# A change to a kernel

A Trainium2 kernel in raw Bass. Each change is traced through the code before it is run; then its result is given, and at the end why.

## The inputs

From the reference program:

~~~python
D_MODEL = 2048
BATCH = 1
SEQ = 256
DEPTH = 1
DEC_BATCH = 8
DEC_SEQ = 4
PAST_LEN = 2048
PAGE_SIZE = 128
N_META = 16
D_CONV = D_MODEL
CONV_W = 3
GLA_HEADS = 4
GLA_DK = D_MODEL // 2 // GLA_HEADS
GLA_DV = D_MODEL // GLA_HEADS
GLA_HK = GLA_HEADS * GLA_DK
GLA_HV = GLA_HEADS * GLA_DV
GATE_RANK = 16
GATE_NORM = 16.0
CHUNK = 64
D_FF = 4 * D_MODEL
ALPHA = (2 * DEPTH) ** 0.25
BETA = (8 * DEPTH) ** -0.25
EPS = 1e-5
SPLITS = (D_CONV, D_CONV, D_CONV, GLA_HK, GLA_HK, GLA_HV, GLA_HV, GATE_RANK, D_MODEL, D_MODEL)
D_IN_PROJ = D_CONV * 3 + GLA_HK * 2 + GLA_HV * 2 + GATE_RANK + D_MODEL * 2
kernel_name = 'gated_conv_gla_hybrid_step'
_drawn_inputs = setup_inputs
def setup_inputs(seed: int = 0) -> dict:
    key = jax.random.key(seed)
    ks = jax.random.split(key, 20)
    f32 = jnp.float32
    n = lambda k, shape, s: jax.random.normal(k, shape, f32) * s
    return {
        'x_prompt': n(ks[0], (BATCH, SEQ, D_MODEL), 1.0),
        'x_sample': n(ks[1], (DEC_BATCH, DEC_SEQ, D_MODEL), 1.0),
        'state_conv': n(ks[2], (DEPTH, DEC_BATCH, CONV_W - 1, D_CONV), 1.0),
        'state_gla': n(ks[3], (DEPTH, DEC_BATCH, GLA_HEADS, GLA_DK, GLA_DV), 1.0),
        'meta': n(ks[4], (N_META, D_MODEL), 1.0),
        'ln_in_w': 1.0 + n(ks[5], (D_MODEL,), 0.02),
        'ln_in_b': n(ks[6], (D_MODEL,), 0.02),
        'w_in': n(ks[7], (DEPTH, D_MODEL, D_IN_PROJ), D_MODEL ** -0.5),
        'conv_w': n(ks[8], (DEPTH, CONV_W, D_CONV), CONV_W ** -0.5),
        'w_a2': n(ks[9], (DEPTH, GATE_RANK, GLA_HK), GATE_RANK ** -0.5),
        'b_a2': n(ks[10], (DEPTH, GLA_HK), 0.1),
        'gn_w': 1.0 + n(ks[11], (DEPTH, GLA_DV), 0.02),
        'w_o': n(ks[12], (DEPTH, D_MODEL, D_MODEL), BETA * D_MODEL ** -0.5),
        'ln1_w': 1.0 + n(ks[13], (DEPTH, D_MODEL), 0.02),
        'ln1_b': n(ks[14], (DEPTH, D_MODEL), 0.02),
        'w1': n(ks[15], (DEPTH, D_MODEL, D_FF), D_MODEL ** -0.5),
        'w2': n(ks[16], (DEPTH, D_FF, D_MODEL), BETA * D_FF ** -0.5),
        'ln2_w': 1.0 + n(ks[17], (DEPTH, D_MODEL), 0.02),
        'ln2_b': n(ks[18], (DEPTH, D_MODEL), 0.02),
    }
def setup_inputs(seed=0):
    import zlib
    import numpy as np
    out = dict(_drawn_inputs(seed))
    spreads = {}
    factors = {'gn_w': 8.0, 'ln1_b': 2.674, 'ln2_w': 2.819, 'ln2_b': 2.841}
    for name, (base, spread) in spreads.items():
        noise = np.random.default_rng([zlib.crc32(name.encode()), seed]).standard_normal(out[name].shape)
        drawn = base * np.exp(spread * noise) if base else spread * noise
        out[name] = __import__('jax').numpy.asarray(drawn.astype(out[name].dtype))
    for name, factor in factors.items():
        out[name] = (out[name] * factor).astype(out[name].dtype)
    return out
~~~

## The kernel

This version passes the check below. Parts that the changes do not touch are left out, as marked.

~~~python
from contextlib import ExitStack
import concourse.bass as bass
from concourse import mybir
F32 = mybir.dt.float32
F32R = mybir.dt.float32r
BF16 = mybir.dt.bfloat16
ALU = mybir.AluOpType
ACT = mybir.ActivationFunctionType
AX_X = mybir.AxisListType.X
P = 128
D = 2048
KT = D // P
META, SEQ = 16, 256
NSEQ, DSEQ = 8, 4
DEC = NSEQ * DSEQ
PROMPT = META + SEQ
T = PROMPT + DEC
N = T - META
HEADS, DK, DV = 4, 256, 512
DT = DK // P
RANK = 16
FF = 4 * D
# ... lines 23 to 26 left out
NB = GW // P
UK = 2
UNITS = KT // UK
SLOTS = 4
HG = 8
# ... lines 32 to 34 left out
TT = 96
NTT = N // TT
FB = FF // D
# ... lines 38 to 40 left out
P_INW, P_INB, P_LW, P_LB, P_BA, P_GN, P_CW = 0, 16, 32, 48, 64, 72, 76
P_ALL = P_CW + CW * KT
LEVELS = [1, 2, 4, 8, 16, 32, 64]
USES = [
# ... lines 45 to 49 left out
BEFORE = [7, 6, 5, 1]
# ... lines 51 to 61 left out
QW = Q_LO + 48
def build(nc, x_prompt, x_sample, state_conv, state_gla, meta, ln_in_w, ln_in_b, w_in, conv_w,
# ... lines 64 to 66 left out
    with ExitStack() as ctx:
        scope = [ctx]
        def sb(name, shape, dt=F32):
            return scope[-1].enter_context(nc.sbuf_tensor(name, shape, dt))
        def sem(name):
            return ctx.enter_context(nc.semaphore(name))
# ... lines 73 to 75 left out
        x_hi = sb("x_hi", [P, KT, T], F32R)
        x_lo = sb("x_lo", [P, KT, T], F32R)
        mix = sb("mix", [P, KT, N])
        ident = sb("ident", [P, P])
        ones = sb("ones", [P, P])
        params = sb("params", [P, P_ALL])
# ... lines 82 to 88 left out
        stage = sb("stage", [P, NB, N])
# ... lines 90 to 99 left out
        def phase(alloc):
            with ExitStack() as inner:
                scope.append(inner)
                got = alloc()
                scope.pop()
            return got
# ... lines 106 to 123 left out
        hb = phase(head_buffers)
# ... lines 125 to 130 left out
        def state_parts():
            return sb("s_hi", [P, 2, DT, DV], F32R), sb("s_lo", [P, 2, DT, DV], F32R)
        def o2_parts():
            return sb("o2_low", [48, DV]), sb("o2_sum", [48, DV])
        def tail_buffers():
# ... lines 136 to 147 stand in the diff
        gbank = [ctx.enter_context(nc.psum_tensor(f"gbank{n}", [P, 512], F32)) for n in range(4)]
        raw_landed = [sem(f"raw_landed{s}") for s in range(SLOTS)]
        k_landed = [sem(f"k_landed{s}") for s in range(SLOTS)]
        hi_ready = sem("hi_ready")
        lo_ready = sem("lo_ready")
        units_used = sem("units_used")
        bank_full = sem("bank_full")
        bank_free = [sem(f"bank_free{n}") for n in range(NB)]
        g_full = [sem(f"g_full{n}") for n in range(4)]
        g_free = [sem(f"g_free{n}") for n in range(4)]
# ... lines 158 to 178 left out
        dve_step = sem("dve_step")
# ... lines 180 to 215 left out
        m_ready = sem("m_ready")
        tail_stored = sem("tail_stored")
        fhi_ready = sem("fhi_ready")
        f_ready = sem("f_ready")
        x_staged = sem("x_staged")
# ... lines 221 to 226 stand in the diff
        acc_ready = sem("acc_ready")
        sq2_ready = sem("sq2_ready")
        row_scaled = sem("row_scaled")
        rows_seen = sem("rows_seen")
        ln_split = sem("ln_split")
# ... lines 232 to 240 left out
        def banks_full(g, n):
            return NB * g + n + 1
        def bank_frees(g):
            return g + 2
# ... lines 245 to 254 left out
        G_END = [BEFORE[k] + len(USES[k]) * HEADS for k in range(4)]
        WO_G, FF_G = HG * HEADS, HG * HEADS + NB
        LAST_B = FB - 1
        def w1_group(b, j):
            return FF_G + 2 * NB * b + j
# ... lines 260 to 262 left out
        def alone(engine):
            engine.sem_inc(waits_alone, 1)
        PIECES = [(t, slice(q * GW, (q + 1) * GW)) for q in range(D // GW) for t in range(NTT)]
        shift_bank = [*bank, *gbank[0:3]]
        def split_hi(act, g, i, with_k=None):
            s = i % SLOTS
            act.wait_ge(raw_landed[s], landed(g, i))
            if with_k is not None:
                act.wait_ge(k_landed[s], 16 * (2 * with_k + 1 + i // SLOTS))
            if i >= SLOTS:
                act.wait_ge(units_used, (UNITS - 1) * g + i - SLOTS + 1)
            elif not (isinstance(g, int) and g == 0):
                if i < SLOTS - 1:
                    act.wait_ge(units_used, (UNITS - 1) * (g - 1) + i + SLOTS + 1)
                else:
                    act.wait_ge(bank_full, banks_full(g - 1, NB - 1))
            nc.scalar.activation(w_hi[:, s, :, :], raw[:, s, :, :], ACT.Copy).then_inc(hi_ready, 1)
        def split_lo(dve, g, i):
            s = i % SLOTS
            dve.wait_ge(hi_ready, UNITS * g + i + 1)
            nc.vector.tensor_tensor(w_lo[:, s, :, :], raw[:, s, :, :], w_hi[:, s, :, :].bitcast(F32),
                                    ALU.subtract).then_inc(lo_ready, 1)
        def dense_group(pe, g, a_hi, a_lo, cols, operand=None, between=None, after=None, second=None):
            for i in range(UNITS):
                s = i % SLOTS
                pe.wait_ge(lo_ready, SLOTS + UNITS * g + i + 1)
                if operand is not None:
                    pe.wait_ge(*operand(i))
                for n in range(NB):
                    if i == 0:
                        pe.wait_ge(bank_free[n], bank_frees(g - 1))
                    c0, c1 = cols[n]
                    out = bank[n][:, 0:c1 - c0]
                    for kk in range(UK):
                        kt = UK * i + kk
                        if kt == 1 and n == 0 and second is not None:
                            pe.wait_ge(*second)
                        wh, wl = w_hi[:, s, kk, n * P:(n + 1) * P], w_lo[:, s, kk, n * P:(n + 1) * P]
                        nc.tensor.matmul(out, wh, a_hi[:, kt, c0:c1], start=(kt == 0), stop=False)
                        nc.tensor.matmul(out, wh, a_lo[:, kt, c0:c1], start=False, stop=False)
                        last = nc.tensor.matmul(out, wl, a_hi[:, kt, c0:c1], start=False, stop=(kt == KT - 1))
                    if i == UNITS - 1:
                        last.then_inc(bank_full, 1)
                if i < UNITS - 1:
                    last.then_inc(units_used, 1)
                if i == SLOTS - 1 and between is not None:
# ... lines 309 to 324 stand in the diff
        def transpose(out, in_, rows):
            return nc.tensor.transpose(out, in_, ident[0:rows, 0:rows])
        def row_transposes(pe, first, g, free=None):
            for n in range(NB):
                pe.wait_ge(bank_free[n], bank_frees(g))
                for t in range(NTT):
                    if n == 0:
                        pe.wait_ge(*((g_free[t], first(t)) if free is None else free(t)))
                    last = transpose(gbank[t][0:TT, n * P:(n + 1) * P], stage[:, n, t * TT:(t + 1) * TT], P)
# ... lines 334 to 337 left out
        def _(sp):
            sp.dma_start(xrow[0:META, 2, :], x_prompt[0, 2 * P - META:SEQ, :]).then_inc(x_landed[2], 16)
            sp.dma_start(xrow[META:META + DEC, 2, :], x_sample.rearrange("a b d -> (a b) d")).then_inc(x_landed[2], 16)
            sp.dma_start(xrow[0:META, 0, :], meta).then_inc(x_landed[0], 16)
            sp.dma_start(xrow[META:P, 0, 0:D // 2], x_prompt[0, 0:P - META, 0:D // 2]).then_inc(x_landed[0], 16)
            sp.dma_start(xrow[META:P, 0, D // 2:D], x_prompt[0, 0:P - META, D // 2:D]).then_inc(x_half_landed[0], 16)
            sp.dma_start(xrow[:, 1, 0:D // 2], x_prompt[0, P - META:2 * P - META, 0:D // 2]).then_inc(x_landed[1], 16)
            sp.dma_start(xrow[:, 1, D // 2:D], x_prompt[0, P - META:2 * P - META, D // 2:D]).then_inc(x_half_landed[1], 16)
            for src, at, rows in [(ln_in_w, P_INW, 16), (ln_in_b, P_INB, 16), (ln1_w[0], P_LW, 16), (ln1_b[0], P_LB, 16),
                                  (b_a2[0], P_BA, 8), (gn_w[0], P_GN, 4)]:
                sp.dma_start(prow[at:at + rows, :], src.rearrange("(r c) -> r c", c=P)).then_inc(prow_landed, 16)
            sp.dma_start(prow[P_CW:P_ALL, :], conv_w[0].rearrange("w (r c) -> (w r) c", c=P)).then_inc(prow_landed, 16)
            sp.dma_start(wa1[:, :, :], w_in[:, WA:WA + P].rearrange("(k p) c -> p k c", p=P)).then_inc(wa1_landed, 16)
            def load_unit(u, slot, src):
                sp.wait_ge(lo_ready, u + 1)
                alone(sp)
                sp.dma_start(raw[:, slot, :, :], src.rearrange("(k p) c -> p k c", p=P))\
                    .then_inc(raw_landed[slot], 16)
            def load_group(g, w, row0, col):
                for i in range(UNITS):
                    load_unit(UNITS * g + i, i % SLOTS, w[bass.ds(row0 + i * UK * P, UK * P), bass.ds(col, GW)])
            for h in range(HEADS):
                for j, first in enumerate([CC, None, WV, CX, CB, WGA, WG, WGB]):
                    if first is not None:
                        load_group(HG * h + j, w_in, 0, first + h * GW)
                        continue
                    for i in range(UNITS):
                        s, rows = i % SLOTS, slice(i * UK * P, (i + 1) * UK * P)
                        sp.wait_ge(lo_ready, UNITS * (HG * h + j) + i + 1)
                        sp.dma_start(raw[:, s, :, 0:DK], w_in[rows, bass.ds(WQ + h * DK, DK)]
# ... lines 368 to 379 stand in the diff
                a, e = t * TT, (t + 1) * TT
                n_prompt = min(e, SEQ) - a
                sp.dma_start(y_prompt[0, a:a + n_prompt, c], yrow[0:n_prompt, t, c]).then_inc(out_stored, 16)
                if n_prompt < TT:
                    sp.dma_start(y_sample.rearrange("a b d -> (a b) d")[:, c],
                                 yrow[n_prompt:TT, t, c]).then_inc(out_stored, 16)
            sp.wait_ge(out_stored, 16 * (D // GW) * (NTT + 1))
            for s in range(S0_SLOTS):
                sp.wait_ge(s0_stored[s], 1 + 16 * HEADS * len(range(s, NSEQ, S0_SLOTS)))
            sp.wait_ge(S_stored, 1 + 16 * HEADS)
            sp.wait_ge(tail_stored, 1 + 32 * HEADS)
        @block.tensor
        def _(pe):
# ... lines 393 to 473 left out
            def sequences(h, j):
                if j not in PIECE_SEQS:
                    return None
                def after(unit):
# ... lines 478 to 499 left out
            for h in range(HEADS):
                for j in range(HG):
# ... lines 502 to 558 left out
                            last = nc.tensor.matmul(gbank[0][:, :], qh[:, d, :], S[:, d, :], start=False,
                                                    stop=(d == DT - 1))
                        last.then_inc(g_full[0], 1)
                        state_update(h, "s1", ktok[:, 1, :, :], vtok[:, 1, :])
                    if j == 7:
                        rows_to_features(h, 3, "o2T", (lambda n: gbank[3][:, n * 48:(n + 1) * 48],
# ... lines 565 to 589 stand in the diff
            used = [NB + 1, NB, NB]
            def row_bank_free(j):
# ... lines 592 to 598 stand in the diff
            pe.wait_ge(nb_parts_ready, 1)
            for t in range(NTT):
                last = transpose(gbank[3][0:5, t * TT:(t + 1) * TT], nb_parts[0:TT, t, :].bitcast(F32), TT)
            last.then_inc(nb_cols_full, 1)
            pe.wait_ge(nb_cols_ready, 1)
            pe.wait_ge(ln_parts_landed, 16 * 5)
            for m, (t, c) in enumerate(PIECES):
                k = m % len(shift_bank)
                if k == m and k < NB:
                    pe.wait_ge(bank_free[k], bank_frees(END_G))
                elif k == m:
                    pe.wait_ge(row_scaled, NTT * (NB - 1) + k - NB + 1)
# ... lines 611 to 615 left out
        def _(act):
# ... lines 617 to 627 left out
            def normalise_rows(i, rows, count):
                act.wait_ge(row_scale, count)
                nc.scalar.activation(xrow[0:rows, i, :], xrow[0:rows, i, :], ACT.Identity, bias=nbias[0:rows, i:i + 1],
                                     scale=rstd[0:rows, i:i + 1]).then_inc(row_done, 1)
            normalise_rows(0, P, 1)
            act.wait_ge(g_full[0], 1)
            nc.scalar.activation(params[:, :], gbank[0][:, 0:P_ALL], ACT.Copy).then_inc(g_free[0], 1)
            normalise_rows(2, T - 2 * P, 2)
            act.wait_ge(g_full[1], 1)
            nc.scalar.activation(stT[:, :, :], gbank[1][:, 0:16 * KT], ACT.Copy).then_inc(g_free[1], 1)
            act.wait_ge(wa1_landed, 16)
            act.wait_ge(const_ready, 1)
            nc.scalar.activation(wa1_parts[:, :, 0:RANK], wa1[:, :, 0:RANK], ACT.Copy).then_inc(wa1_split, 1)
            act.wait_ge(g_free[0], 1)
            for k in range(KT):
# ... lines 643 to 646 left out
                nc.scalar.activation(hf[:, k % HF_SLOTS, :], gbank[n][:, 0:T], ACT.Identity,
                                     bias=params[:, P_INB + k:P_INB + k + 1],
                                     scale=params[:, P_INW + k:P_INW + k + 1]).then_inc(g_free[n], 1)
# ... lines 650 to 655 left out
            def evacuate(g, dst, func, scale=1.0):
                for n in range(NB):
                    act.wait_ge(bank_full, banks_full(g, n))
                    nc.scalar.activation(dst(n), bank[n][:, 0:dst(n).shape[-1]], func,
                                         scale=(scale if n < DT else 1.0)).then_inc(bank_free[n], 1)
            def normalise(h, c, k, use, rows, summed=None):
                o = gbank[k] if summed is None else summed
                act.wait_ge(g_full[k], g_filled(h, k, use))
                nc.scalar.activation(junk[0:rows, :], o[0:rows, :], ACT.Square,
                                     accum_out=ss[0:rows, c:c + 1]).then_inc(ss_ready, 1)
                act.wait_ge(rs_ready, 3 * h + c + 1)
                if summed is None:
                    act.wait_ge(g_full[2], g_filled(h, 2, f"s{c}"))
                dst = vtok[0:rows, c, :] if summed is None else o2_low[:, :]
                nc.scalar.activation(dst, o[0:rows, :], ACT.Copy,
                                     scale=rs[0:rows, c:c + 1]).then_inc(g_free[k], 1)
# ... lines 672 to 695 left out
            def head(h, final=False):
                for j in range(HG):
                    g = HG * h + j
                    for i in range(SLOTS, UNITS):
# ... lines 700 to 708 left out
                        if j == 3 and i < 7:
                            lv = i - SLOTS
                            act.wait_ge(dist_ready, 7 * h + 4 + lv + 1)
                            nc.scalar.activation(lev[:, lv, :, 0:2 * CHUNK], lev[:, lv, :, 0:2 * CHUNK], ACT.Exp,
                                                 scale=1.0 / 16).then_inc(exp_ready, 1)
# ... lines 714 to 762 left out
                    if j == 0:
                        for d in range(DT):
                            act.wait_ge(g_full[d], g_filled(h, d, f"z{d}"))
                            nc.scalar.activation(lev[:, 2, d, :], gbank[d][:, 0:T], ACT.Identity,
                                                 bias=params[:, bass.ds(P_BA + DT * h + d, 1)]).then_inc(g_free[d], 1)
# ... lines 768 to 770 left out
                        nc.scalar.activation(lev[:, 3, :, :], lev[:, 3, :, :], ACT.Exp, scale=-1.0).then_inc(act_step, 1)
# ... lines 772 to 774 left out
                    if j == 2:
                        act.wait_ge(tail_stored, 32 * h + 1)
                        act.wait_ge(g_full[3], g_filled(h, 3, "kT"))
                        nc.scalar.activation(ktok[:, :, :, :], gbank[3][:, :], ACT.Copy).then_inc(g_free[3], 1)
                    if j == 3:
                        for c, w in enumerate([CHUNK, CHUNK, 48]):
                            act.wait_ge(g_full[c], g_filled(h, c, f"v{c}"))
                            nc.scalar.activation(vtok[0:w, c, :], gbank[c][0:w, :], ACT.Copy).then_inc(g_free[c], 1)
                        act.wait_ge(g_full[3], g_filled(h, 3, "vst"))
                        nc.scalar.activation(vstk[:, :], gbank[3][0:96, :], ACT.Copy).then_inc(g_free[3], 1)
                    if j == 4:
                        act.wait_ge(g_full[3], g_filled(h, 3, "kst"))
                        nc.scalar.activation(kstk[:, :, :], gbank[3][0:96, 0:DK], ACT.Copy).then_inc(g_free[3], 1)
# ... lines 788 to 791 left out
                    if j == 7:
# ... lines 793 to 796 left out
                        act.dma_start(conv_prompt[0, 0, :, bass.ds(h * GW, GW)], tailrow[0:2]).then_inc(tail_stored, 16)
                        act.dma_start(conv_sample[0].rearrange("i c d -> (i c) d")[:, bass.ds(h * GW, GW)],
                                      tailrow[2:18]).then_inc(tail_stored, 16)
                        rows_back(h, 3, "o2T", 48, 0, 2 * CHUNK - META)
            def group_splits(g, first):
                for i in range(first, UNITS):
                    split_hi(act, g, i)
                for i in range(SLOTS - 1):
                    split_hi(act, g + 1, i)
            def next_splits(g):
                for i in range(SLOTS - 1, SLOTS + 1):
                    split_hi(act, g + 1, i)
            for h in range(HEADS - 1):
                head(h)
# ... lines 811 to 820 stand in the diff
                                                bias=params[:, P_LB + f:P_LB + f + 1],
# ... lines 822 to 850 stand in the diff
                for i in range(SLOTS):
                    split_hi(act, g + 1, i)
            for i in range(SLOTS, UNITS):
                split_hi(act, END_G, i)
            act.wait_ge(nb_cols_full, 1)
            nc.scalar.activation(nb_cols[:, :], gbank[3][0:5, 0:N], ACT.Copy).then_inc(nb_cols_ready, 1)
        @block.vector
        def _(dve):
            dve.sem_inc(lo_ready, SLOTS)
            for n in range(NB):
                dve.sem_inc(bank_free[n], 1)
            nc.vector.memset(carry[:, :], 1.0).then_inc(dve_step, 1)
            dve.wait_ge(dve_step, 1)
# ... lines 864 to 869 left out
            for i, rows in enumerate([P, P]):
# ... lines 871 to 875 left out
                last.then_inc(dve_step, 1)
                dve.wait_ge(dve_step, 2 * i + 2)
                nc.vector.bn_aggr(mv[0:rows, i, :], stats_in[0:rows, i, :, :].rearrange("p q s -> p (q s)"))\
                    .then_inc(dve_step, 1)
                dve.wait_ge(dve_step, 2 * i + 3)
# ... lines 881 to 886 left out
            for k in range(KT):
                n = k % X_BANKS
                dve.wait_ge(g_free[n], X_FIRST[n] + k // X_BANKS + 1)
                nc.vector.tensor_copy(x_hi[:, k, :], hf[:, k % HF_SLOTS, :]).then_inc(x_hi_ready, 1)
                if k % 2 == 0:
                    dve.wait_ge(x_hi_ready, k + 1)
                    nc.vector.tensor_tensor(x_lo[:, k, :], hf[:, k % HF_SLOTS, :], x_hi[:, k, :].bitcast(F32),
                                            ALU.subtract).then_inc(x_lo_ready[0], 1)
# ... lines 895 to 956 left out
            HS = 7 + 2 * NB + 4
# ... lines 958 to 962 left out
            def head(h, final=False):
                step = [0]
# ... lines 965 to 1096 left out
            for k in range(2, HEADS):
                if k == HEADS - 1:
                    dve.wait_ge(tail_stored, 1 + 32 * HEADS)
# ... lines 1100 to 1113 left out
            def scale_rows(m):
                c = bass.ds(m * GW, GW)
                for t in range(NTT):
                    nc.vector.tensor_tensor(yrow[0:TT, t, c], gbank[t][0:TT, :], ln_w_row[0:TT, c], ALU.mult)\
                        .then_inc(row_scaled, 1)
            AFTER = STEP0 + HS * HEADS
            def residual(j):
                for n in range(NB):
                    dve.wait_ge(bank_full, banks_full(WO_G + j, n))
                    nc.vector.scalar_tensor_tensor(out=stage[:, n, :], in0=stage[:, n, :], scalar=ALPHA,
                                                   in1=bank[n][:, 0:N], op0=ALU.mult, op1=ALU.add)\
                        .then_inc(bank_free[n], 1)
            def stage_x(j):
# ... lines 1127 to 1132 stand in the diff
            stage_x(0)
            for i in range(SLOTS - 1):
# ... lines 1135 to 1144 stand in the diff
                    split_lo(dve, WO_G + j + 1, i)
# ... lines 1146 to 1156 stand in the diff
                chain(last)
                nc.vector.tensor_scalar(var[0:TT, :], mv[0:TT, :, 1], EPS, None, ALU.add).then_inc(row_stats, 1)
            for t in range(NTT):
                dve.wait_ge(g_free[t], G_END[t] + NB)
            aggregate()
            for t in range(NTT):
                last = nc.vector.tensor_scalar(diag[0:TT, 0, t, :], ident[0:TT, 0:TT], mv[0:TT, t, 0:1], None, ALU.mult)
            last.then_inc(diag_ready, 1)
            dve.wait_ge(row_scale, 3)
            for t in range(NTT):
# ... lines 1167 to 1172 stand in the diff
                a, e = NORM_STEPS[i]
                dve.wait_ge(stage_copied, max(a // NB + 1, NB - 1))
                x = mix[:, a:e, :]
# ... lines 1176 to 1196 stand in the diff
                    dve.wait_ge(f_ready, HEADS + NB * b + j)
# ... lines 1198 to 1207 stand in the diff
                        dve.wait_ge(bank_full, banks_full(g, n))
                        acc = mix[:, bass.ds(NB * j + n, 1), :]
                        nc.vector.tensor_tensor(acc, acc, bank[n][:, 0:N], ALU.add).then_inc(bank_free[n], 1)
                    for i in range(SLOTS - 1, SLOTS + 1):
                        split_lo(dve, g + 1, i)
            up(LAST_B)
            def last_sum(j):
                for n in range(NB):
                    dve.wait_ge(bank_full, banks_full(w2_group(LAST_B, j), n))
                    nc.vector.tensor_tensor(stage[:, n, :], mix[:, bass.ds(NB * j + n, 1), :], bank[n][:, 0:N],
                                            ALU.add).then_inc(bank_free[n], 1)
            used = [NB + 1, NB, NB]
            full2 = [G_END[t] + used[t] for t in range(NTT)]
            g0 = w2_group(LAST_B, 0)
            group_splits(g0, SLOTS - 1)
            last_sum(0)
# ... lines 1224 to 1230 stand in the diff
                scale_rows(j - 1)
                for i in range(SLOTS - 1):
                    split_lo(dve, g0 + j + 1, i)
                last_sum(j)
                split_lo(dve, g0 + j + 1, SLOTS - 1)
            for i in range(SLOTS, UNITS):
                split_lo(dve, END_G, i)
# ... lines 1238 to 1241 left out
            dve.wait_ge(rows_seen, NTT * NB)
# ... lines 1243 to 1249 left out
            nc.vector.tensor_tensor(nb_parts[0:TT, :, 1], nbias[0:TT, :], nb_parts[0:TT, :, 0].bitcast(F32),
                                    ALU.subtract).then_inc(nb_parts_ready, 1)
            dve.wait_ge(row_scaled, NTT * NB)
            for m, (t, c) in enumerate(PIECES):
                y = yrow[0:TT, t, c]
                dve.wait_ge(shift_full, m + 1)
                nc.vector.scalar_tensor_tensor(out=y, in0=y, scalar=rstd[0:TT, t:t + 1],
                                               in1=shift_bank[m % len(shift_bank)][0:TT, :],
                                               op0=ALU.mult, op1=ALU.add).then_inc(yb_ready, 1)
        @block.gpsimd
        def _(pool):
            pstep = [0]
            def seq(ins):
                ins.then_inc(pool_seq, 1)
# ... lines 1264 to 1345 left out
            for h in range(HEADS):
# ... lines 1347 to 1378 left out
                def columns(d, at):
                    flat, step = q_parts[:, d, :, :].rearrange("p a b -> p (a b)"), QW + DSEQ
# ... lines 1381 to 1400 left out
                nc.gpsimd.tensor_tensor(kst[:, :, DEC:2 * DEC], kh[:, :, PROMPT:T], kst[:, :, 0:DEC].bitcast(F32),
                                        ALU.subtract).then_inc(qk_pool, 1)
                pool.wait_ge(bank_free[NB - 1], bank_frees(HG * h + 2))
# ... lines 1404 to 1407 left out
                nc.gpsimd.tensor_tensor(vst[:, :, 2 * DEC:3 * DEC], V[:, :, PROMPT:T], vst[:, :, 0:DEC].bitcast(F32),
                                        ALU.subtract).then_inc(vst_ready, 1)
# ... lines 1410 to 1425 left out
                for j in (5, 6, 7):
                    if j == 7:
                        pool.wait_ge(bank_free[NB - 1], bank_frees(HG * h + 6))
                        nc.gpsimd.tensor_tensor(QK[:, :, 0:N], QK[:, :, 0:N], Fs[:, :, :], ALU.mult)\
# ... lines 1430 to 1432 left out
                            select_keys(h, i + 2)
                    deviation(h, j - 5, 48 if j == 7 else CHUNK)
                    for i in PIECE_SEQS[j]:
                        if i + S0_SLOTS < NSEQ:
                            load_state(h, i + S0_SLOTS)
# ... lines 1438 to 1444 stand in the diff
            inverse_deviation(3)
            pool.wait_ge(bank_free[NB - 1], bank_frees(WO_G + NB - 1))
            nc.gpsimd.tensor_copy(mix[:, KT - NB:KT, :], stage[:, :, :]).then_inc(stage_copied, 1)
            for s in range(S0_SLOTS):
                pool.wait_ge(s0_stored[s], 1 + 16 * HEADS * len(range(s, NSEQ, S0_SLOTS)))
            pool.wait_ge(tail_stored, 1 + 32 * HEADS)
# ... lines 1451 to 1473 stand in the diff
                c = slice(q * GW, (q + 1) * GW)
                nc.gpsimd.tensor_copy(ln_hi[:, c], ln_rows[:, c]).then_inc(ln_split, 1)
            for q in range(NB):
                c = slice(q * GW, (q + 1) * GW)
                pool.wait_ge(ln_split, q + 1)
                nc.gpsimd.tensor_tensor(ln_lo[:, c], ln_rows[:, c], ln_hi[:, c].bitcast(F32), ALU.subtract)\
                    .then_inc(ln_split, 1)
            pool.wait_ge(ln_split, 2 * NB)
            for at, row in enumerate((ln_hi[0:1, :], ln_hi[0:1, :], ln_lo[0:1, :], ln_hi[1:2, :], ln_lo[1:2, :])):
# ... lines 1483 to 1486 left out
_OUTS = [(1, SEQ, D), (NSEQ, DSEQ, D), (1, 1, CW - 1, D), (1, 1, HEADS, DK, DV), (1, NSEQ, CW - 1, D),
# ... lines 1488 to 1503 left out
~~~

## The check

Each version is built for the chip and then run in the instruction-level simulator with its race detector on. The run must end, and the outputs must be finite and agree with the reference within bounds. A version can fail by a data race, a semaphore race, a deadlock, NaN or inf, wrong values, a read of memory that it has not written, or a refusal by the build. The simulator fills memory that was never written with NaN and refuses most reads of bytes that still belong to an earlier tile. The race detector takes semaphore waits and drains, with what follows from them, as order. Queue order serves between TensorE's matmuls and transposes, except in the row-tile case below; on another engine it does not order a compute instruction's write after an earlier compute instruction's read, whatever the distance. It also counts as data races, when nothing orders them, two engines on one PSUM bank and 32-partition quadrant, reads included; two matmuls from different row tiles of one tiling mode into one bank and quadrant; and two Pool instructions in which different Q7 cores both read or both write the same 16 partitions, the cores being counted from each operand's start partition. A wait on an engine's compute instruction covers its earlier compute instructions. Most reads of SBUF or PSUM bytes last written under another tensor's name are refused, padding included.

## Change 1, to the kernel above

~~~diff
--- before.py
+++ after.py
@@ -136,12 +136,12 @@
             return (sb("f_hi", [P, KT, N], F32R), sb("f_lo", [P, KT, N], F32R),
                     sb("pair", [P, 2, NB, N]), sb("diag", [P, 2, NTT, TT]), sb("yrow", [P, NTT, D]),
                     sb("ln_w_row", [P, D]), sb("ln_rows", [2, D]), sb("nb_parts", [P, NTT, 5], F32R),
-                    sb("nb_cols", [5, N], F32R))
+                    sb("nb_cols", [5, N], F32R), sb("wb_cols", [P, NB, 2]))
         s_hi, s_lo = phase(state_parts)
         o2_low, o2_sum = phase(o2_parts)
         scope.pop()
         consts.close()
-        f_hi, f_lo, pair, diag, yrow, ln_w_row, ln_rows, nb_parts, nb_cols = phase(tail_buffers)
+        f_hi, f_lo, pair, diag, yrow, ln_w_row, ln_rows, nb_parts, nb_cols, wb_cols = phase(tail_buffers)
         x_hi_flat, x_lo_flat = (x[:, :, :].rearrange("p k t -> p (k t)") for x in (x_hi, x_lo))
         ln_hi, ln_lo, ln_parts = x_hi_flat[0:2, 0:D], x_hi_flat[0:2, D:2 * D], x_lo_flat[0:5, 0:D]
         bank = [ctx.enter_context(nc.psum_tensor(f"bank{n}", [P, 512], F32)) for n in range(NB)]
@@ -221,6 +221,11 @@
         stage_copied = sem("stage_copied")
         diag_ready = sem("diag_ready")
         norm_ready = sem("norm_ready")
+        rw_hi_ready = sem("rw_hi_ready")
+        rw_ready = sem("rw_ready")
+        up0_cols = sem("up0_cols")
+        up0_scaled = sem("up0_scaled")
+        up0_relu = sem("up0_relu")
         aff_ready = sem("aff_ready")
         x1hi_ready = sem("x1hi_ready")
         x1_ready = [sem("x1_ready_even"), sem("x1_ready_odd")]
@@ -309,16 +314,15 @@
                     between()
                 if after is not None:
                     after(i)
-        NORM_STEPS = [(0, 1), (1, 2)] + [(k, k + UK) for k in range(UK, KT, UK)]
-        def unit_of(step):
-            return NORM_STEPS[step][0] // UK
+        NORM_STEPS = [(k, k + UK) for k in range(0, KT, UK)]
         def x1_count(i):
-            return x1_ready[i % 2], (i // 2 + 1 if i % 2 else i // 2 + (1 if i == 0 else 2))
+            return x1_ready[i % 2], i // 2 + 1
         def split_x1(engine, ops, i):
             kk = slice(*NORM_STEPS[i])
             engine.wait_ge(x1hi_ready, i + 1)
             ops.tensor_tensor(x_lo[:, kk, META:T], mix[:, kk, :], x_hi[:, kk, META:T].bitcast(F32), ALU.subtract)\
-                .then_inc(x1_ready[unit_of(i) % 2], 1)
+                .then_inc(x1_ready[i % 2], 1)
+        RAW = [(META - 2, T)] * NB
         ALL, OUT, MIX = [(0, T)] * NB, [(META, T)] * NB, [(0, N)] * NB
         CONV = [(CONV0, T)] * NB
         GROUP_COLS = [CONV, OUT[:DT] + ALL[DT:], ALL, CONV, OUT, OUT, OUT, OUT]
@@ -368,12 +372,12 @@
                                      .rearrange("(k p) c -> p k c", p=P)).then_inc(raw_landed[s], 16)
                         sp.dma_start(raw[:, s, :, DK:GW], w_in[rows, bass.ds(WK + h * DK, DK)]
                                      .rearrange("(k p) c -> p k c", p=P)).then_inc(k_landed[s], 16)
-            with sp.Fori(0, NB) as j:
+            for j in range(0, NB):
                 load_group(WO_G + j, w_o, 0, j * GW)
-            with sp.Fori(0, FB) as b:
-                with sp.Fori(0, NB) as j:
+            for b in range(0, FB):
+                for j in range(0, NB):
                     load_group(w1_group(b, j), w1, 0, b * D + j * GW)
-                with sp.Fori(0, NB) as j:
+                for j in range(0, NB):
                     load_group(w2_group(b, j), w2, b * D, j * GW)
             for m, (t, c) in enumerate(PIECES):
                 sp.wait_ge(yb_ready, m + 1)
@@ -565,25 +569,32 @@
                                                        lambda n: o2_low[:, n * P:(n + 1) * P]), 48)
             mix_part = lambda i: (f_ready, i // 2 + 1)
             dense_group(pe, WO_G, f_hi, f_lo, MIX, mix_part)
-            with pe.Fori(1, NB) as j:
+            for j in range(1, NB):
                 dense_group(pe, WO_G + j, f_hi, f_lo, MIX, mix_part,
                             between=lambda: row_transposes(pe, lambda t: G_END[t] + j - 1, WO_G + j - 1))
             row_transposes(pe, lambda t: G_END[t] + NB - 1, WO_G + NB - 1)
-            for m, k in enumerate([3, 0]):
-                pe.wait_ge(diag_ready, m + 1)
-                pe.wait_ge(g_free[k], G_END[3] if k == 3 else G_END[0] + NB)
-                for t in range(NTT):
-                    last = nc.tensor.matmul(gbank[k][:, t * TT:(t + 1) * TT], ones[0:TT, :], diag[0:TT, m, t, :],
-                                            start=True, stop=True)
-                last.then_inc(g_full[k], 1)
+            def statistics_spread(i):
+                if i != SLOTS - 2:
+                    return
+                for m, k in enumerate([3, 0]):
+                    pe.wait_ge(diag_ready, m + 1)
+                    pe.wait_ge(g_free[k], G_END[3] if k == 3 else G_END[0] + NB)
+                    for t in range(NTT):
+                        last = nc.tensor.matmul(gbank[k][:, t * TT:(t + 1) * TT], ones[0:TT, :], diag[0:TT, m, t, :],
+                                                start=True, stop=True)
+                    last.then_inc(g_full[k], 1)
             def up(b):
-                with pe.Fori(0, NB) as j:
-                    dense_group(pe, w1_group(b, j), x_hi, x_lo, OUT, x1_count, second=(x1_ready[0], 2))
+                for j in range(0, NB):
+                    if b == 0 and j == 0:
+                        dense_group(pe, FF_G, x_hi, x_lo, RAW, lambda i: (rw_ready, UK * (i + 1)),
+                                    after=statistics_spread)
+                    else:
+                        dense_group(pe, w1_group(b, j), x_hi, x_lo, OUT, x1_count)
             def down_part(b):
                 return lambda i: (f_ready, HEADS + NB * b + i // 2 + 1)
-            with pe.Fori(0, LAST_B) as b:
+            for b in range(0, LAST_B):
                 up(b)
-                with pe.Fori(0, NB) as j:
+                for j in range(0, NB):
                     dense_group(pe, w2_group(b, j), f_hi, f_lo, MIX, down_part(b))
             up(LAST_B)
             dense_group(pe, w2_group(LAST_B, 0), f_hi, f_lo, MIX, down_part(LAST_B))
@@ -592,7 +603,7 @@
                 return lambda t: (row_scaled, NTT * j + t + 1)
             dense_group(pe, w2_group(LAST_B, 1), f_hi, f_lo, MIX, down_part(LAST_B),
                         between=lambda: row_transposes(pe, lambda t: G_END[t] + used[t], w2_group(LAST_B, 0)))
-            with pe.Fori(2, NB) as j:
+            for j in range(2, NB):
                 dense_group(pe, w2_group(LAST_B, j), f_hi, f_lo, MIX, down_part(LAST_B),
                             between=lambda: row_transposes(pe, None, w2_group(LAST_B, j - 1), row_bank_free(j - 2)))
             row_transposes(pe, None, END_G, row_bank_free(NB - 2))
@@ -811,10 +822,16 @@
             head(HEADS - 1, final=True)
             for k in range(2, HEADS):
                 merged_hi(k)
-            with act.Fori(0, NB) as j:
+            for j in range(0, NB):
                 group_splits(WO_G + j, SLOTS)
                 split_hi(act, WO_G + j + 1, SLOTS - 1)
-            for i, (a, e) in enumerate(NORM_STEPS):
+                for n in range(NB):
+                    k = NB * j + n
+                    act.wait_ge(bank_free[n], bank_frees(WO_G + j))
+                    nc.scalar.activation(x_hi[:, k, META:T], stage[:, n, :], ACT.Identity,
+                                         scale=params[:, P_LW + k:P_LW + k + 1]).then_inc(rw_hi_ready, 1)
+            def affine(i):
+                a, e = NORM_STEPS[i]
                 act.wait_ge(norm_ready, i + 1)
                 for f in range(a, e):
                     last = nc.scalar.activation(mix[:, f, :], mix[:, f, :], ACT.Identity,
@@ -822,29 +839,50 @@
                                                 scale=params[:, P_LW + f:P_LW + f + 1])
                 last.then_inc(aff_ready, 1)
                 act.wait_ge(aff_ready, i + 1)
+                if i < UNITS - 1:
+                    act.wait_ge(units_used, (UNITS - 1) * FF_G + i + 1)
+                else:
+                    act.wait_ge(bank_full, banks_full(FF_G, NB - 1))
                 nc.scalar.activation(x_hi[:, a:e, META:T], mix[:, a:e, :], ACT.Copy).then_inc(x1hi_ready, 1)
-                if unit_of(i) == UNITS - 4:
-                    split_hi(act, FF_G, SLOTS)
+            for i in range(SLOTS, UNITS - 1):
+                split_hi(act, FF_G, i)
+            affine(0)
+            split_hi(act, FF_G, UNITS - 1)
+            affine(1)
+            split_hi(act, FF_G + 1, 0)
+            affine(2)
+            split_hi(act, FF_G + 1, 1)
+            affine(3)
+            split_hi(act, FF_G + 1, 2)
+            for n in range(NB):
+                act.wait_ge(up0_scaled, n + 1)
+                nc.scalar.activation(pair[:, 0, n, :], pair[:, 0, n, :], ACT.Relu, bias=wb_cols[:, n, 1:2], scale=-1.0)\
+                    .then_inc(up0_relu, 1)
+            split_hi(act, FF_G + 1, SLOTS - 1)
+            affine(4)
+            split_hi(act, FF_G + 1, SLOTS)
+            for i in range(5, UNITS):
+                affine(i)
             def relu_group(g):
                 for n in range(NB):
                     act.wait_ge(bank_full, banks_full(g, n))
                     nc.scalar.activation(pair[:, 0, n, :], bank[n][:, 0:N], ACT.Relu).then_inc(bank_free[n], 1)
             def up(b):
-                with act.Fori(0, NB) as j:
+                for j in range(1 if b == 0 else 0, NB):
                     g = w1_group(b, j)
                     group_splits(g, SLOTS + 1)
                     act.wait_ge(sq2_ready, NB * b + j + 1)
                     relu_group(g)
                     next_splits(g)
-            with act.Fori(0, LAST_B) as b:
+            for b in range(0, LAST_B):
                 up(b)
-                with act.Fori(0, NB) as j:
+                for j in range(0, NB):
                     group_splits(w2_group(b, j), SLOTS + 1)
                     next_splits(w2_group(b, j))
             up(LAST_B)
             group_splits(w2_group(LAST_B, 0), SLOTS + 1)
             split_hi(act, w2_group(LAST_B, 1), SLOTS - 1)
-            with act.Fori(1, NB - 1) as j:
+            for j in range(1, NB - 1):
                 g = w2_group(LAST_B, j)
                 for i in range(SLOTS, UNITS):
                     split_hi(act, g, i)
@@ -1127,6 +1165,20 @@
                 f = bass.ds(NB * j, NB)
                 nc.vector.tensor_tensor(stage[:, :, :], x_hi[:, f, META:T].bitcast(F32), x_lo[:, f, META:T].bitcast(F32),
                                         ALU.add).then_inc(x_staged, 1)
+            def weighted_low(j):
+                for n in range(NB):
+                    k = NB * j + n
+                    dve.wait_ge(rw_hi_ready, k + 1)
+                    nc.vector.scalar_tensor_tensor(out=x_lo[:, k, META:T], in0=stage[:, n, :],
+                                                   scalar=params[:, P_LW + k:P_LW + k + 1],
+                                                   in1=x_hi[:, k, META:T].bitcast(F32), op0=ALU.mult, op1=ALU.subtract)\
+                        .then_inc(rw_ready, 1)
+            n_link = [0]
+            def chain(ins):
+                ins.then_inc(dve_step, 1)
+                n_link[0] += 1
+                dve.wait_ge(dve_step, AFTER + n_link[0])
+            ln_columns = params[:, P_LW:P_LW + 2 * KT].rearrange("p (c k) -> p k c", k=KT)
             full1 = [G_END[t] for t in range(NTT)]
             for i in range(SLOTS, UNITS):
                 split_lo(dve, WO_G, i)
@@ -1135,10 +1187,14 @@
                 split_lo(dve, WO_G + 1, i)
             dve.wait_ge(x_staged, 1)
             residual(0)
-            with dve.Fori(1, NB) as j:
+            chain(nc.vector.tensor_copy(x_hi[:, :, META - 2:META], ln_columns))
+            nc.vector.tensor_tensor(x_lo[:, :, META - 2:META], ln_columns, x_hi[:, :, META - 2:META].bitcast(F32),
+                                    ALU.subtract)
+            for j in range(1, NB):
                 for i in range(SLOTS - 1, UNITS):
                     split_lo(dve, WO_G + j, i)
                 row_stats_of(j - 1, lambda t: full1[t] + j)
+                weighted_low(j - 1)
                 dve.wait_ge(stage_copied, j)
                 stage_x(j)
                 for i in range(SLOTS - 1):
@@ -1146,11 +1202,6 @@
                 dve.wait_ge(x_staged, j + 1)
                 residual(j)
             row_stats_of(NB - 1, lambda t: full1[t] + NB)
-            n_link = [0]
-            def chain(ins):
-                ins.then_inc(dve_step, 1)
-                n_link[0] += 1
-                dve.wait_ge(dve_step, AFTER + n_link[0])
             def aggregate():
                 for t in range(NTT):
                     last = nc.vector.bn_aggr(mv[0:TT, t, :], stats[0:TT, t, :, :].rearrange("p q s -> p (q s)"))
@@ -1167,6 +1218,9 @@
                 last = nc.vector.tensor_scalar(diag[0:TT, 1, t, :], ident[0:TT, 0:TT], rstd[0:TT, t:t + 1], None, ALU.mult)
             last.then_inc(diag_ready, 1)
             split_lo(dve, FF_G, SLOTS - 1)
+            weighted_low(NB - 1)
+            for i in range(SLOTS, UNITS - 1):
+                split_lo(dve, FF_G, i)
             dve.wait_ge(g_full[3], G_END[3] + 1)
             dve.wait_ge(g_full[0], G_END[0] + NB + 1)
             def normalise(i):
@@ -1176,21 +1230,43 @@
                 chain(nc.vector.tensor_tensor(x, x, gbank[3][:, None, 0:N].to_broadcast([P, e - a, N]), ALU.subtract))
                 nc.vector.tensor_tensor(x, x, gbank[0][:, None, 0:N].to_broadcast([P, e - a, N]), ALU.mult)\
                     .then_inc(norm_ready, 1)
+            def first_up():
+                for n in range(NB):
+                    dve.wait_ge(bank_full, banks_full(FF_G, n))
+                    nc.vector.tensor_copy(wb_cols[:, n, :], bank[n][:, 0:2]).then_inc(up0_cols, 1)
+                    dve.wait_ge(up0_cols, n + 1)
+                    z = pair[:, 0, n, :]
+                    nc.vector.scalar_tensor_tensor(out=z, in0=gbank[3][:, 0:N], scalar=wb_cols[:, n, 0:1],
+                                                   in1=bank[n][:, 2:N + 2], op0=ALU.mult, op1=ALU.subtract)\
+                        .then_inc(bank_free[n], 1)
+                    dve.wait_ge(bank_free[n], bank_frees(FF_G))
+                    nc.vector.tensor_tensor(z, z, gbank[0][:, 0:N], ALU.mult).then_inc(up0_scaled, 1)
             normalise(0)
             normalise(1)
-            for i in range(len(NORM_STEPS)):
-                if unit_of(i) % 2 == 0:
-                    split_x1(dve, nc.vector, i)
-                if i == 1:
-                    normalise(2)
-                if 0 < i < len(NORM_STEPS) - 2:
-                    normalise(i + 2)
-                if unit_of(i) == UNITS - 3:
-                    split_lo(dve, FF_G, SLOTS)
+            split_lo(dve, FF_G, UNITS - 1)
+            normalise(2)
+            normalise(3)
+            split_x1(dve, nc.vector, 0)
+            split_lo(dve, FF_G + 1, 0)
+            split_x1(dve, nc.vector, 2)
+            split_lo(dve, FF_G + 1, 1)
+            first_up()
+            split_lo(dve, FF_G + 1, 2)
+            dve.sem_inc(sq2_ready, 1)
+            dve.wait_ge(up0_relu, NB)
+            nc.vector.tensor_tensor(pair[:, 1, :, :], pair[:, 0, :, :], pair[:, 0, :, :], ALU.mult)\
+                .then_inc(sq2_ready, 1)
+            normalise(4)
+            split_lo(dve, FF_G + 1, SLOTS - 1)
+            normalise(5)
+            normalise(6)
+            split_x1(dve, nc.vector, 4)
+            normalise(7)
+            split_lo(dve, FF_G + 1, SLOTS)
+            split_x1(dve, nc.vector, 6)
             dve.sem_inc(g_free[0], 1)
-            dve.sem_inc(sq2_ready, 1)
             def up(b):
-                with dve.Fori(0, NB) as j:
+                for j in range(1 if b == 0 else 0, NB):
                     g = w1_group(b, j)
                     group_splits(g)
                     dve.wait_ge(bank_free[NB - 1], bank_frees(g))
@@ -1198,10 +1274,10 @@
                     nc.vector.tensor_tensor(pair[:, 1, :, :], pair[:, 0, :, :], pair[:, 0, :, :], ALU.mult)\
                         .then_inc(sq2_ready, 1)
                     split_lo(dve, g + 1, SLOTS)
-            with dve.Fori(0, LAST_B) as b:
+            for b in range(0, LAST_B):
                 up(b)
                 dve.wait_ge(acc_ready, NB)
-                with dve.Fori(0, NB) as j:
+                for j in range(0, NB):
                     g = w2_group(b, j)
                     group_splits(g, SLOTS - 1)
                     for n in range(NB):
@@ -1224,7 +1300,7 @@
             split_lo(dve, g0 + 1, SLOTS - 1)
             dve.wait_ge(lnrow_landed, 16 * 3)
             nc.vector.memset(nb_parts[0:TT, :, 3:5].bitcast(F32), 1.0)
-            with dve.Fori(1, NB - 1) as j:
+            for j in range(1, NB - 1):
                 for i in range(SLOTS, UNITS):
                     split_lo(dve, g0 + j, i)
                 row_stats_of(j - 1, lambda t: full2[t] + j, False)
@@ -1438,7 +1514,7 @@
             def inverse_deviation(m):
                 pool.wait_ge(row_stats, m)
                 nc.gpsimd.tensor_tensor(rstd[0:TT, :], var[0:TT, :], minus_half[0:TT, :], ALU.pow).then_inc(row_scale, 1)
-            with pool.Fori(0, NB - 1) as j:
+            for j in range(0, NB - 1):
                 pool.wait_ge(bank_free[NB - 1], bank_frees(WO_G + j))
                 alone(pool)
                 nc.gpsimd.tensor_copy(mix[:, bass.ds(NB * j, NB), :], stage[:, :, :]).then_inc(stage_copied, 1)
@@ -1451,23 +1527,27 @@
             pool.dma_start(ln_w_row[0:TT, :], ln2_w[0:1, :].to_broadcast([TT, D])).then_inc(lnrow_landed, 16)
             pool.dma_start(ln_rows[0:1, :], ln2_w[0:1, :]).then_inc(lnrow_landed, 16)
             pool.dma_start(ln_rows[1:2, :], ln2_b[0:1, :]).then_inc(lnrow_landed, 16)
-            for i in range(len(NORM_STEPS)):
-                if unit_of(i) % 2:
-                    split_x1(pool, nc.gpsimd, i)
+            def split_square(b, j):
+                pool.wait_ge(sq2_ready, NB * b + j + 2)
+                alone(pool)
+                f = slice(NB * j, NB * (j + 1))
+                nc.gpsimd.tensor_copy(f_hi[:, f, :], pair[:, 1, :, :]).then_inc(fhi_ready, 1)
+                pool.wait_ge(fhi_ready, HEADS + NB * b + j + 1)
+                nc.gpsimd.tensor_tensor(f_lo[:, f, :], pair[:, 1, :, :], f_hi[:, f, :].bitcast(F32), ALU.subtract)\
+                    .then_inc(f_ready, 1)
+            split_x1(pool, nc.gpsimd, 1)
+            split_x1(pool, nc.gpsimd, 3)
+            split_square(0, 0)
+            split_x1(pool, nc.gpsimd, 5)
+            split_x1(pool, nc.gpsimd, 7)
             for k in range(NB):
-                pool.wait_ge(x1_ready[0], k + 2)
+                pool.wait_ge(x1_ready[0], k + 1)
                 pool.wait_ge(x1_ready[1], k + 1)
                 x = mix[:, NB * k:NB * (k + 1), :]
                 nc.gpsimd.tensor_scalar(x, x, ALPHA, None, ALU.mult).then_inc(acc_ready, 1)
-            with pool.Fori(0, FB) as b:
-                with pool.Fori(0, NB) as j:
-                    pool.wait_ge(sq2_ready, NB * b + j + 2)
-                    alone(pool)
-                    f = bass.ds(NB * j, NB)
-                    nc.gpsimd.tensor_copy(f_hi[:, f, :], pair[:, 1, :, :]).then_inc(fhi_ready, 1)
-                    pool.wait_ge(fhi_ready, HEADS + NB * b + j + 1)
-                    nc.gpsimd.tensor_tensor(f_lo[:, f, :], pair[:, 1, :, :], f_hi[:, f, :].bitcast(F32), ALU.subtract)\
-                        .then_inc(f_ready, 1)
+            for b in range(0, FB):
+                for j in range(1 if b == 0 else 0, NB):
+                    split_square(b, j)
             pool.wait_ge(lnrow_landed, 16 * 3)
             pool.wait_ge(f_ready, HEADS + NB * FB)
             for q in range(NB):
~~~

### Trace

1. Hunks in order.
 - Tail buffers gain `wb_cols` [P, NB, 2], 32 bytes per partition. New semaphores are `rw_hi_ready`, `rw_ready`, `up0_cols`, `up0_scaled` and `up0_relu`.
 - `NORM_STEPS` becomes eight pairs. `x1_count`, `split_x1` and the new `RAW` columns (14, 304) follow.
 - All `Fori` loops become Python loops.
 - TensorE: the statistics broadcast moves into `after` of group FF_G, which now reads weighted raw values.
 - ScalarE: scaled writes of `x_hi`, then a reordered affine and split sequence, then a Relu on `pair`.
 - VectorE: `weighted_low` on `x_lo`, the `ln_columns` copy, `chain` moved up, `first_up`, and a reordered sequence.
 - Pool: `split_square` becomes a function and its first call moves earlier.

2. Algebra of the first up group. With r the residual, the wanted value is rstd*(W(r*w) - mean*Ww) + Wb. `first_up` forms `gbank[3] * wb_cols[:, n, 0:1] - bank[n][:, 2:N+2]`, multiplies it by `gbank[0]` (rstd), and Relu takes `scale=-1.0, bias=wb_cols[:, n, 1:2]`. The signs agree. `ln_columns` covers params 32 to 63, so c=0 is the weight and c=1 the bias. The output has 290 fp32 columns, under 512 for one bank.

3. Operands. The first `scalar_tensor_tensor` of `first_up` has `gbank[3]` and `bank[n]` as two tensor inputs, both in PSUM. The PSUM page of the Trainium skill says a VectorE instruction may take at most one tensor input from PSUM: given two, the second is read as zeros with no error. So this is a real fault: `bank[n]` would be read as zeros on the chip. Whether the build refuses it or the simulator models it, the page does not say. The `[P, 1]` scalar is in SBUF and does not count. The earlier residual code has one PSUM input only.

4. Does the write of `x_hi` by ScalarE hit a live reader? For j=0, n=0 it waits `bank_free[0] >= bank_frees(WO_G)`, that is 34. VectorE raises that in `residual(0)`, which follows `dve.wait_ge(x_staged, 1)`. So `stage_x(0)` has finished reading `x_hi`. TensorE is reading `f_hi` by then, and its head matmuls precede the `bank_full` that `residual(0)` waited on. This place is ordered.

5. Does `weighted_low(0)` read finished values? It waits `rw_hi_ready >= 1..4`, which follows `bank_free[n]`, which follows the residual. Its `x_lo` write follows the `stage_x(0)` read through `x_staged`. The reads and this write are covered.

6. What of `stage` afterwards? Trip j=1 on VectorE runs:
 - `row_stats_of(0, ...)`
 - `weighted_low(0)`, whose four instructions read `in0=stage[:, n, :]` and increment `rw_ready`
 - `dve.wait_ge(stage_copied, j)`
 - `stage_x(1)`, which writes `stage[:, :, :]`

 Could a wait between them cover the four reads? `stage_copied >= 1` comes from Pool's copy, which waits only on `bank_free[NB - 1]` of WO_G, raised by `residual(0)` before `weighted_low(0)` existed in the queue. ScalarE's `rw_hi_ready` likewise depends on nothing in `weighted_low`. Inside `stage_x` the printed lines are `f = bass.ds(...)` and the add, with no wait. `rw_ready` is waited on only by TensorE in FF_G, after all four WO groups.

7. So the `n=3` instruction, which reads `stage[:, 3, :]`, and the following write of the same bytes by `stage_x(1)` are on one queue with no semaphore between. The check states that on VectorE queue order does not order a write after an earlier read, whatever the distance. The same holds for n=0 to 2, since the waits between them are on ScalarE. Trips j=2 and j=3 repeat it. Before the change `stage` had no such extra VectorE reader: the in-place residual was covered through `bank_free` and Pool's `stage_copied`.

8. The `ln_columns` copy writes columns 14 and 15 of `x_hi` after `residual(0)`. `chain` waits AFTER+1, and `x_lo` columns follow. TensorE reads them after `rw_ready >= 2`, incremented by later VectorE instructions, so they are covered.

9. Deadlock check, FF_G.
 - TensorE unit 0 needs `rw_ready` 2 and split 0. Units 0 to 2 do not need the statistics, and after unit 2 they are spread from `diag_ready` 1 and 2, both earlier on VectorE.
 - ScalarE splits 4 to 6 wait for units 0 to 2, then `affine(0)` waits for `norm_ready` 1 and unit 0. VectorE reaches `normalise(0)` after its splits 4 to 6. Split 7 waits for unit 3.
 - `split_hi(FF_G + 1, 0)` waits for unit 4, and VectorE takes it after `split_x1(0)`, whose `x1hi_ready` 1 is early.
 - `first_up` waits for `bank_full` of FF_G, with all eight splits done.
 - The Relus need `up0_scaled` 1 to 4; VectorE then waits `up0_relu` 4 and raises `sq2_ready` to 2. `affine(4)` needs `norm_ready` 5, which follows. `split_hi(FF_G + 1, 4)` needs unit 0 of the next group, which needs `x1_ready[0]` 1.
 - Pool takes steps 1 and 3, then `sq2_ready` 2, then 5 and 7. No cycle appears.

10. Overwrites of `x_hi` by `affine(i)` wait for `units_used` 7*FF_G + i + 1, or `bank_full` for i=7. `split_x1` follows `x1hi_ready`. TensorE's reads of unit i are finished, so these are ordered. `x1_count(7)` is the odd semaphore at 4, matching Pool's four increments.

11. Weighing. Two faults stand: the unordered VectorE write over `stage` at j=1 (present on every schedule), and the instruction with two PSUM inputs in `first_up`. A build check on the latter would come first, but the Trainium skill says the hardware reports no error and names no such refusal. In the simulation the `stage` race is met well before `first_up`. The forecast is a data race, with a refusal or wrong values as the lesser possibilities.

Verdict before the run: it fails with a data race (chance of passing: 8 in 100).

### Result

The version was refused by the build.

~~~text
AssertionError: scalar_tensor_tensor: in0 and in1 cannot both be in PSUM; an instruction reads at most one non-scalar input from PSUM (copy one to SBUF first)
  line 1581, in kernel: build(nc, *args)
  line 895, in build: @block.vector
  line 1253, in _: first_up()
  line 1239, in first_up: nc.vector.scalar_tensor_tensor(out=z, in0=gbank[3][:, 0:N], scalar=wb_cols[:, n, 0:1],
~~~

## Trying a fix

Step 3 found this fault: line 1239's `in0=gbank[3]` and `in1=bank[n]` are both PSUM, and the build refuses them when line 1253 calls `first_up`. The mean product must reach SBUF first; `z` can hold it. Step 7's `stage` race stands beside it and is mended too.

~~~diff
--- before.py
+++ after.py
@@ -1196,4 +1196,5 @@
                 row_stats_of(j - 1, lambda t: full1[t] + j)
                 weighted_low(j - 1)
+                dve.wait_ge(rw_ready, NB * j)
                 dve.wait_ge(stage_copied, j)
                 stage_x(j)
@@ -1232,12 +1233,14 @@
                     .then_inc(norm_ready, 1)
             def first_up():
+                for s in range(S0_SLOTS):
+                    dve.wait_ge(s0_stored[s], 1 + 16 * HEADS * len(range(s, NSEQ, S0_SLOTS)))
                 for n in range(NB):
                     dve.wait_ge(bank_full, banks_full(FF_G, n))
                     nc.vector.tensor_copy(wb_cols[:, n, :], bank[n][:, 0:2]).then_inc(up0_cols, 1)
-                    dve.wait_ge(up0_cols, n + 1)
+                    dve.wait_ge(up0_cols, 2 * n + 1)
                     z = pair[:, 0, n, :]
-                    nc.vector.scalar_tensor_tensor(out=z, in0=gbank[3][:, 0:N], scalar=wb_cols[:, n, 0:1],
-                                                   in1=bank[n][:, 2:N + 2], op0=ALU.mult, op1=ALU.subtract)\
-                        .then_inc(bank_free[n], 1)
+                    nc.vector.tensor_scalar(z, gbank[3][:, 0:N], wb_cols[:, n, 0:1], None, ALU.mult).then_inc(up0_cols, 1)
+                    dve.wait_ge(up0_cols, 2 * n + 2)
+                    nc.vector.tensor_tensor(z, z, bank[n][:, 2:N + 2], ALU.subtract).then_inc(bank_free[n], 1)
                     dve.wait_ge(bank_free[n], bank_frees(FF_G))
                     nc.vector.tensor_tensor(z, z, gbank[0][:, 0:N], ALU.mult).then_inc(up0_scaled, 1)
~~~

Each instruction now has one PSUM input, and `up0_cols` counts two per bank. Waiting for `rw_ready` at `NB * j` puts the `stage` reads before `stage_x(j)`. The first up group no longer follows Pool's `s0_stored` waits through `split_x1`, so `first_up` takes them itself, as `pair` or `wb_cols` likely overlays a state slot. An unprinted overlay or another lost order could still fail; passing is likelier than not. Chance of passing: 66 in 100.

The patched version passed the check.

The run confirms that the refusal is gone and that the check passes, though not on a chip. Splitting the fused operation cures the fault, at the price of one instruction and one wait more per bank. It did not have to be the mean product that reaches SBUF: by the message, a copy of either PSUM operand to SBUF would also have met the rule. The `s0_stored` loop rests on a guess at left-out buffer layouts and adds order that the faults found do not call for. It was not run alone.

## Why change 1 failed

The rule that decides the case is the builder's: an instruction reads at most one non-scalar input from PSUM. The PSUM page of the Trainium skill gives the same limit for VectorE. Before the change `relu_group` took the first up group's banks one at a time on ScalarE, and each `normalise` instruction paired one PSUM bank with `mix` in SBUF. The refusal comes while VectorE's block is built, before any simulation.

On a chip. The build refuses this version, so no program exists and nothing reaches a chip.

The trace in hindsight. The forecast of a failure was right, but its kind was wrong. Step 3 found the fault exactly, and step 11 granted that a build check would come first, but ranked the `stage` race ahead, since that race is met earlier in the simulation. Its ground for discounting the build check was that the hardware reports no error, which is no evidence that the builder lets the instruction through. The check lists "a refusal by the build", and the `psum_tensor` lines show the memory of both operands, so refusal deserved first place.

The second fault, in steps 6 and 7, holds under the check's stated rule but was not run in this version. The patched version adds `dve.wait_ge(rw_ready, NB * j)`, so it does not have that race.

To carry over. When a change gives a VectorE instruction two tensor inputs, look up the memory of each: two in PSUM is refused when the kernel is built, and that ranks above any race found on the page.
